# A change to a kernel

A Trainium2 kernel in Tile. Each change is traced through the code before it is run; then its result is given, and at the end why.

## The inputs

From the reference program:

~~~python
D_MODEL = 1024
BATCH = 1
SEQ = 256
DEPTH = 2
EPS = 1e-6
D_FF = 4 * D_MODEL
CONV_CH = D_MODEL // 2
CONV_WIDTH = 31
ATTN_HEAD_DIM = 64
ATTN_HEADS = (D_MODEL // 2) // ATTN_HEAD_DIM
ATTN_WIDTH = ATTN_HEADS * ATTN_HEAD_DIM
MOBA_BLOCK = 256
MOBA_TOP_K = 3
MOBA_Q_CHUNK = 32
AB_IN_WIDTH = 2 * CONV_CH + 3 * ATTN_WIDTH
AB_OUT_WIDTH = CONV_CH + ATTN_WIDTH
LRU_WIDTH = D_MODEL
LRU_HEADS = 8
LRU_BLOCK = LRU_WIDTH // LRU_HEADS
LRU_CONV_WIDTH = 4
LRU_C = 8.0
N_EVEN = (DEPTH + 1) // 2
N_ODD = DEPTH // 2
kernel_name = "hybrid_conformer_moba_rglru_block"
_drawn_inputs = setup_inputs
def setup_inputs(seed: int = 0) -> dict:
    key = jax.random.key(seed)
    ks = iter(jax.random.split(key, 32))
    f32 = jnp.float32
    def nrm(shape, fan_in):
        return jax.random.normal(next(ks), shape, f32) * (fan_in ** -0.5)
    def gain(shape):
        return 1.0 + 0.02 * jax.random.normal(next(ks), shape, f32)
    def bias(shape):
        return 0.01 * jax.random.normal(next(ks), shape, f32)
    x = jax.random.normal(next(ks), (BATCH, SEQ, D_MODEL), f32)
    a_c = jax.random.uniform(next(ks), (N_ODD, LRU_WIDTH), f32, 0.9, 0.999)
    a_base = a_c ** (1.0 / LRU_C)
    lam = jnp.log(a_base) - jnp.log1p(-a_base)
    return {
        "x": x,
        "mix_norm": gain((DEPTH, D_MODEL)),
        "mlp_norm": gain((DEPTH, D_MODEL)),
        "w_up": nrm((DEPTH, D_MODEL, D_FF), D_MODEL),
        "w_down": nrm((DEPTH, D_FF, D_MODEL), D_FF),
        "ab_w_in": nrm((N_EVEN, D_MODEL, AB_IN_WIDTH), D_MODEL),
        "ab_conv_w": nrm((N_EVEN, CONV_WIDTH, CONV_CH), CONV_WIDTH),
        "ab_ln_g": gain((N_EVEN, CONV_CH)),
        "ab_ln_b": bias((N_EVEN, CONV_CH)),
        "ab_w_out": nrm((N_EVEN, AB_OUT_WIDTH, D_MODEL), AB_OUT_WIDTH),
        "c_w_in": nrm((N_ODD, D_MODEL, 2 * LRU_WIDTH), D_MODEL),
        "c_conv_w": nrm((N_ODD, LRU_CONV_WIDTH, LRU_WIDTH), LRU_CONV_WIDTH),
        "c_conv_b": bias((N_ODD, LRU_WIDTH)),
        "c_w_r": nrm((N_ODD, LRU_HEADS, LRU_BLOCK, LRU_BLOCK), LRU_BLOCK),
        "c_b_r": bias((N_ODD, LRU_HEADS, LRU_BLOCK)),
        "c_w_i": nrm((N_ODD, LRU_HEADS, LRU_BLOCK, LRU_BLOCK), LRU_BLOCK),
        "c_b_i": bias((N_ODD, LRU_HEADS, LRU_BLOCK)),
        "c_lambda": lam,
        "c_w_out": nrm((N_ODD, LRU_WIDTH, D_MODEL), LRU_WIDTH),
        "final_norm": gain((D_MODEL,)),
    }
def setup_inputs(seed=0):
    import zlib
    import numpy as np
    out = dict(_drawn_inputs(seed))
    spreads = {}
    factors = {'mix_norm': 2.85,
     'ab_ln_g': 14.1,
     'ab_ln_b': 27.884,
     'c_conv_b': 23.405,
     'c_b_r': 64.0,
     'c_b_i': 81.824,
     'final_norm': 23.476,
     'mlp_norm': 5.207}
    for name, (base, spread) in spreads.items():
        noise = np.random.default_rng([zlib.crc32(name.encode()), seed]).standard_normal(out[name].shape)
        drawn = base * np.exp(spread * noise) if base else spread * noise
        out[name] = __import__('jax').numpy.asarray(drawn.astype(out[name].dtype))
    for name, factor in factors.items():
        out[name] = (out[name] * factor).astype(out[name].dtype)
    return out
~~~

## The kernel

This version passes the check below.

~~~python
from collections import deque
from contextlib import ExitStack
import concourse.bass as bass
import concourse.tile as tile
from concourse import mybir
from concourse._compat import with_exitstack
from concourse.masks import make_identity
F32 = mybir.dt.float32
F32R = mybir.dt.float32r
AF = mybir.ActivationFunctionType
OP = mybir.AluOpType
P = 128
S = 256
D = 1024
KD = D // P
NF = 4096 // P
CONVW = 31
EPS = 1e-6
BIG = 1e30
NRAW = 4
NSPL = 6
LOOK = 3
@with_exitstack
def hybrid_trunk(ctx, tc, x, mix_norm, mlp_norm, w_up, w_down, ab_w_in, ab_conv_w, ab_ln_g, ab_ln_b,
                 ab_w_out, c_w_in, c_conv_w, c_conv_b, c_w_r, c_b_r, c_w_i, c_b_i, c_lambda,
                 c_w_out, final_norm, out):
    nc = tc.nc
    V, A, G, T = nc.vector, nc.scalar, nc.gpsimd, nc.tensor
    consts = ctx.enter_context(tc.tile_pool(name="consts", bufs=1))
    raws = ctx.enter_context(tc.tile_pool(name="raws", bufs=NRAW))
    spl = ctx.enter_context(tc.tile_pool(name="spl", bufs=NSPL))
    act = ctx.enter_context(tc.tile_pool(name="act", bufs=1))
    work = ctx.enter_context(tc.tile_pool(name="work", bufs=2))
    psum = ctx.enter_context(tc.tile_pool(name="psum", bufs=4, space=bass.MemoryType.PSUM))
    ctx.enter_context(tc.manual_schedule(engines={mybir.EngineType.PE,mybir.EngineType.SP}))
    stage = [ExitStack(), None]
    def new_stage(name):
        stage[0].close()
        stage[0] = ExitStack()
        if name:
            stage[1] = stage[0].enter_context(tc.tile_pool(name=name, bufs=1, reuse_waits="tile"))
    def st(tag, shape=(P, S), bufs=1):
        return stage[1].tile(list(shape), F32, name=tag, tag=tag, bufs=bufs)
    new_stage("layer0")
    def bank(tag):
        return psum.tile([P, 512], F32, name="bank" + tag, tag="bank" + tag)
    def wk(tag, shape=(P, S), dt=F32, bufs=2):
        return work.tile(list(shape), dt, name=tag, tag=tag, bufs=bufs)
    pieces, units = [], []
    raw, WH, WL = {}, {}, {}
    at = {"dma": 0, "split": 0}
    share = [0]
    def piece(kind, ap, n):
        pieces.append((kind, ap, n))
        first = len(units)
        for j in range(n):
            units.append((len(pieces) - 1, j))
        return list(range(first, first + n))
    def cols(w, c0, n):
        return piece("k", w.rearrange("(k p) c -> p k c", p=P)[:, :, c0 * P:(c0 + n) * P], n)
    def rows(ap, n=1):
        return piece("r", ap, n)
    def issue(eng=None):
        p = at["dma"]
        if p >= len(pieces):
            return
        kind, ap, n = pieces[p]
        t = raws.tile([P, 2048], F32, name="raw")
        a = ap.shape[1]
        (eng or nc.sync).dma_start(t[:, :n * 1024].rearrange("p (a b) -> p a b", a=a), ap)
        raw[p] = t
        at["dma"] = p + 1
    def split_next(parts=2):
        u = at["split"]
        at["split"] = u + 1
        p, j = units[u]
        kind, _, n = pieces[p]
        if kind == "k":
            src = raw[p][:, :n * 1024].rearrange("p (k c) -> p k c", k=KD)[:, :, j * P:(j + 1) * P]
        else:
            src = raw[p][:, j * 1024:(j + 1) * 1024].rearrange("p (k c) -> p k c", k=KD)
        wh = spl.tile([P, KD, P], F32R, name="wh")
        wl = spl.tile([P, KD, P], F32R, name="wl")
        st = KD // parts
        for h in range(parts):
            s = slice(h * st, (h + 1) * st)
            A.activation(wh[:, s], src[:, s], AF.Copy)
            eng = G if share[0] > (u * parts + h) % 4 else V
            eng.tensor_tensor(wl[:, s], src[:, s], wh[:, s].bitcast(F32), op=OP.subtract)
        WH[u], WL[u] = wh, wl
        if j == n - 1:
            issue()
    spent = set()
    def ahead(u, parts=2):
        while at["split"] <= min(u, len(units) - 1):
            if at["split"] >= NSPL and at["split"] - NSPL not in spent:
                return
            split_next(parts)
    def weights(u):
        ahead(u)
        assert u in WH, u
        spent.add(u)
        return WH[u], WL[u]
    w_in = ab_w_in[0]
    u_gate, u_val, u_q, u_k, u_o = {}, {}, {}, {}, {}
    for c in range(4):
        u_gate[c], = cols(w_in, 4 + c, 1)
        u_val[c], = cols(w_in, c, 1)
    wv = w_in.rearrange("(k p) c -> p k c", p=P)[:, :, 2048:2560]
    u_v = rows(wv[:, 0:4], 2) + rows(wv[:, 4:8], 2)
    for c in (0, 2):
        u_q[c], u_q[c + 1] = cols(w_in, 8 + c, 2)
        u_k[c], u_k[c + 1] = cols(w_in, 12 + c, 2)
    wo = ab_w_out[0].rearrange("(k p) c -> p k c", p=P)
    o_order = [4, 5, 6, 7, 0, 1, 2, 3]
    for i in range(0, 8, 2):
        a = o_order[i]
        u_o[a], u_o[a + 1] = rows(wo[:, a:a + 2], 2)
    def mlp_units(layer):
        up, dn = {}, {}
        wd = w_down[layer].rearrange("(f p) c -> p f c", p=P)
        for f in range(0, NF + 4, 2):
            if f < NF:
                up[f], up[f + 1] = cols(w_up[layer], f, 2)
            if f >= 4:
                dn[f - 4], dn[f - 3] = rows(wd[:, f - 4:f - 2], 2)
        return up, dn
    u_up, u_dn = {}, {}
    u_up[0], u_dn[0] = mlp_units(0)
    u_xr, u_gt, u_co = {}, {}, {}
    for c in range(0, 8, 2):
        u_xr[c], u_xr[c + 1] = cols(c_w_in[0], 8 + c, 2)
        if c == 2:
            u_r, = rows(c_w_r[0].rearrange("h i j -> i h j"))
            u_i, = rows(c_w_i[0].rearrange("h i j -> i h j"))
    for c in range(0, 8, 2):
        u_gt[c], u_gt[c + 1] = cols(c_w_in[0], c, 2)
    wco = c_w_out[0].rearrange("(k p) c -> p k c", p=P)
    for i in range(0, 8, 2):
        u_co[i], u_co[i + 1] = rows(wco[:, i:i + 2], 2)
    u_up[1], u_dn[1] = mlp_units(1)
    xrow = st("xrow", (P, 2, D))
    xsrc = x[0].rearrange("(t p) d -> p t d", p=P)
    nc.sync.dma_start(xrow[:, :, 0:512], xsrc[:, :, 0:512])
    issue(nc.scalar)
    nc.sync.dma_start(xrow[:, :, 512:1024], xsrc[:, :, 512:1024])
    ident = consts.tile([P, P], F32, name="ident")
    make_identity(nc, ident)
    prow = st("prow", (P, P))
    R = lambda ap: ap.rearrange("a (b p) -> (a b) p", p=P)
    small = [("mix", R(mix_norm), 16), ("mlp", R(mlp_norm), 16), ("lng", R(ab_ln_g), 4),
             ("lnb", R(ab_ln_b), 4), ("cw", R(c_conv_w[0]), 32), ("cb", R(c_conv_b), 8),
             ("br", c_b_r[0], 8), ("bi", c_b_i[0], 8), ("lam", R(c_lambda), 8)]
    col0 = {}
    r0 = 0
    V.memset(prow, 0.0)
    for name, ap, n in small:
        (nc.scalar if name == "mix" else G).dma_start(prow[r0:r0 + n, :], ap)
        col0[name] = r0
        r0 += n
    wrow = st("wrow", (P, P))
    V.memset(wrow, 0.0)
    G.dma_start(wrow[:CONVW * 4, :], R(ab_conv_w[0]))
    for _ in range(NRAW - 1):
        issue()
    ones = consts.tile([P, P], F32, name="ones")
    V.memset(ones, 1.0)
    eps_t = consts.tile([P, 1], F32, name="eps")
    V.memset(eps_t, EPS)
    pcol = consts.tile([P, P], F32, name="pcol")
    wcol = consts.tile([P, P], F32, name="wcol")
    def par(name, c):
        i = col0[name] + c
        return pcol[:, i:i + 1]
    def mm3(dst, wpair, k, xpair, first, last):
        wh, wl = wpair
        xh, xl = xpair
        for n, (a, b) in enumerate(((wh, xh), (wh, xl), (wl, xh))):
            T.matmul(dst, lhsT=a[:, k, :], rhs=b, start=first and n == 0, stop=last and n == 2,
                     skip_group_check=True)
    def project(dst, u, xs, order=range(KD)):
        w = weights(u)
        order = list(order)
        for i, k in enumerate(order):
            mm3(dst, w, k, xs[k], i == 0, i == KD - 1)
    def split_act(src, scale, tag, bufs):
        h = wk(tag + "h", dt=F32R, bufs=bufs)
        lo = wk(tag + "l", dt=F32R, bufs=bufs)
        if scale is None:
            A.activation(h, src, AF.Copy)
            V.tensor_tensor(lo, src, h.bitcast(F32), op=OP.subtract)
        else:
            A.activation(h, src, AF.Copy, scale=scale)
            V.scalar_tensor_tensor(lo, src, scale, h.bitcast(F32), op0=OP.mult, op1=OP.subtract)
        return h, lo
    xT = [act.tile([P, S], F32, name=f"xT{k}") for k in range(KD)]
    rstd = act.tile([P, S], F32, name="rstd")
    ssum = act.tile([P, S], F32, name="ssum")
    def residual_chunk(k, acc, gname, g0, xs, first, stats=True):
        V.tensor_tensor(xT[k], acc, xT[k], op=OP.add)
        xs[k] = split_act(xT[k], par(gname, g0 + k), "x", KD)
        if first:
            A.activation(ssum, xT[k], AF.Square)
        else:
            sq = wk("nsq")
            A.activation(sq, xT[k], AF.Square)
            G.tensor_tensor(ssum, ssum, sq, op=OP.add)
    def finish_norm():
        b = bank("b")
        T.matmul(b[:, :S], lhsT=ones, rhs=ssum, start=True, stop=True)
        A.activation(rstd, b[:, :S], AF.Sqrt, scale=1.0 / D, bias=eps_t)
        V.reciprocal(rstd, rstd)
    bgq = deque()
    def pump(ns):
        while bgq and ns > 0:
            cost, fn = bgq.popleft()
            fn()
            ns -= cost
    xs = {}
    tb = bank("b")
    for k in range(KD):
        b = bank("a")
        for t in range(2):
            T.transpose(b[:, t * P:(t + 1) * P], xrow[:, t, k * P:(k + 1) * P], ident)
        if k == 0:
            T.transpose(tb[:, :P], prow, ident)
            V.tensor_copy(pcol, tb[:, :P])
        V.tensor_copy(xT[k], b[:, :S])
        xs[k] = split_act(xT[k], par("mix", k), "x", KD)
        if k == 1:
            ahead(0, 4)
    ahead(1, 4)
    scr = st("scr", (P, D))
    rcol = act.tile([P, 2], F32, name="rcol")
    for t in range(2):
        A.activation(scr, xrow[:, t, :], AF.Square, accum_out=rcol[:, t:t + 1])
    A.activation(rcol, rcol, AF.Sqrt, scale=1.0 / D, bias=eps_t)
    V.reciprocal(rcol, rcol)
    diag = st("diag", (P, 2, P))
    for t in range(2):
        V.tensor_scalar(diag[:, t], ident, rcol[:, t:t + 1], None, op0=OP.mult)
    z = st("z", (P, 4, CONVW - 1 + S))
    G.memset(z[:, :, :CONVW - 1], 0.0)
    y = [st(f"y{c}") for c in range(4)]
    ysum = st("ysum")
    dist = st("dist", (P, 384))
    G.iota(dist[:, :P], pattern=[[-1, P]], base=0, channel_multiplier=1,
           allow_small_or_imprecise_dtypes=True)
    G.iota(dist[:, P:], pattern=[[-1, 2 * P]], base=P, channel_multiplier=1,
           allow_small_or_imprecise_dtypes=True)
    for lo, base in ((0, 0), (2 * P, 0)):
        G.affine_select(dist[:, lo:lo + P], dist[:, lo:lo + P], pattern=[[-1, P]],
                        compare_op=OP.is_ge, fill=BIG, base=base, channel_multiplier=1)
    def conv_tap(c, j):
        src = z[:, c, j:j + S]
        w = wcol[:, j * 4 + c:j * 4 + c + 1]
        if j == 0:
            V.tensor_scalar(y[c], src, w, None, op0=OP.mult)
        else:
            V.scalar_tensor_tensor(y[c], src, w, y[c], op0=OP.mult, op1=OP.add)
    share[0] = 3
    for c in range(4):
        bg = bank("b")
        project(bg[:, :S], u_gate[c], xs)
        if c == 0:
            b = bank("a")
            for t in range(2):
                T.matmul(b[:, t * P:(t + 1) * P], lhsT=ones, rhs=diag[:, t], start=t == 0, stop=True,
                         skip_group_check=True)
            T.transpose(b[:, 256:384], wrow, ident)
            V.tensor_copy(rstd, b[:, :S])
            V.tensor_copy(wcol, b[:, 256:384])
        gt = st("gt", bufs=2)
        V.tensor_tensor(gt, bg[:, :S], rstd, op=OP.mult)
        A.activation(gt, gt, AF.Sigmoid)
        G.tensor_tensor(gt, gt, rstd, op=OP.mult)
        ahead(u_gate[c] + LOOK)
        pump(1400)
        bv = bank("b")
        project(bv[:, :S], u_val[c], xs)
        V.tensor_tensor(z[:, c, CONVW - 1:], bv[:, :S], gt, op=OP.mult)
        for j in range(CONVW):
            bgq.append((340, lambda c=c, j=j: conv_tap(c, j)))
        if c == 1:
            bgq.append((0, lambda: G.tensor_tensor(ysum, y[0], y[1], op=OP.add)))
        elif c > 1:
            bgq.append((0, lambda c=c: G.tensor_tensor(ysum, ysum, y[c], op=OP.add)))
        ahead(u_val[c] + LOOK)
        pump(1400)
    vt = st("vt", (P, 2, 512))
    bv2 = [bank("a"), bank("a")]
    for i, u in enumerate(u_v):
        wh, wl = weights(u)
        wh = wh.rearrange("p (a b) c -> p a (b c)", a=2)
        wl = wl.rearrange("p (a b) c -> p a (b c)", a=2)
        for a in range(2):
            k = 2 * i + a
            xh, xl = xs[k]
            for t in range(2):
                s = slice(t * P, (t + 1) * P)
                for n, (p, q) in enumerate(((xh, wh), (xl, wh), (xh, wl))):
                    T.matmul(bv2[t], lhsT=p[:, s], rhs=q[:, a, :], start=k == 0 and n == 0,
                             stop=k == KD - 1 and n == 2)
        ahead(u + LOOK)
        pump(1600)
    for t in range(2):
        A.activation(vt[:, t, :], bv2[t], AF.Copy, scale=rcol[:, t:t + 1])
    bias = st("bias", (P, 8, 384))
    for h in range(8):
        A.activation(bias[:, h, :], dist, AF.Copy, scale=2.0 ** -(h + 1))
    qT = [st(f"qT{c}") for c in range(4)]
    kT = [st(f"kT{c}") for c in range(4)]
    ms = {}
    pT, oB = {}, {}
    def proj_qk(u, dst, scale):
        b = bank("b")
        project(b[:, :S], u, xs)
        V.scalar_tensor_tensor(dst, b[:, :S], scale, rstd, op0=OP.mult, op1=OP.mult)
        ahead(u + LOOK)
    pr = {}
    def scores(h):
        c, r = divmod(h, 2)
        r = slice(64 * r, 64 * r + 64)
        b = bank("b")
        T.matmul(b[:, :P], lhsT=qT[c][r, :P], rhs=kT[c][r, :P], start=True, stop=True)
        T.matmul(b[:, P:384], lhsT=qT[c][r, P:], rhs=kT[c][r, :], start=False, stop=True,
                 skip_group_check=True)
        lg = st("lg", (P, 384), bufs=2)
        mn = wk("mn", (P, 2), bufs=4)
        den = wk("den", (P, 2), bufs=4)
        for t, s in enumerate((slice(0, P), slice(P, 384))):
            V.tensor_tensor_reduce(lg[:, s], b[:, s], bias[:, h, s], 1.0, 3.0e38, op0=OP.add, op1=OP.min,
                                   accum_out=mn[:, t:t + 1])
        for t, s in enumerate((slice(0, P), slice(P, 384))):
            A.activation(lg[:, s], lg[:, s], AF.Exp, scale=-1.0, bias=mn[:, t:t + 1],
                         accum_out=den[:, t:t + 1])
        V.reciprocal(den, den)
        for t, s in enumerate((slice(0, P), slice(P, 384))):
            V.tensor_scalar(lg[:, s], lg[:, s], den[:, t:t + 1], None, op0=OP.mult)
        pr[h] = lg
    def probs_t(h):
        b = bank("b")
        for i in range(3):
            T.transpose(b[:, i * P:(i + 1) * P], pr[h][:, i * P:(i + 1) * P], ident)
        t = st("pT", (P, 384), bufs=3)
        V.tensor_copy(t, b[:, :384])
        pT[h] = t
    mx = {}
    def pv(h):
        c, r = divmod(h, 2)
        if r == 0:
            oB[c] = bank("a" if c < 3 else "b")
        o = oB[c][64 * r:64 * r + 64]
        vs = slice(64 * h, 64 * h + 64)
        T.matmul(o[:, :S], lhsT=vt[:, 0, vs], rhs=pT[h][:, :S], start=True, stop=False)
        T.matmul(o[:, P:S], lhsT=vt[:, 1, vs], rhs=pT[h][:, S:384], start=False, stop=True)
        if r == 1:
            hh = wk("mh", dt=F32R, bufs=KD)
            ll = wk("ml", dt=F32R, bufs=KD)
            of = st("of", bufs=2)
            A.activation(of, oB[c][:, :S], AF.Copy)
            A.activation(hh, of, AF.Copy)
            V.tensor_tensor(ll, of, hh.bitcast(F32), op=OP.subtract)
            mx[4 + c] = (hh, ll)
    def ln_mean():
        b = bank("b")
        T.matmul(b[:, :S], lhsT=ones, rhs=ysum, start=True, stop=True)
        mean = st("mean")
        A.activation(mean, b[:, :S], AF.Copy, scale=1.0 / 512)
        for c in range(4):
            V.tensor_tensor(y[c], y[c], mean, op=OP.subtract)
            if c == 0:
                A.activation(ysum, y[c], AF.Square)
            else:
                sq = wk("nsq")
                A.activation(sq, y[c], AF.Square)
                G.tensor_tensor(ysum, ysum, sq, op=OP.add)
    def ln_out():
        b = bank("b")
        T.matmul(b[:, :S], lhsT=ones, rhs=ysum, start=True, stop=True)
        rs = st("mean")
        A.activation(rs, b[:, :S], AF.Sqrt, scale=1.0 / 512, bias=eps_t)
        V.reciprocal(rs, rs)
        for c in range(4):
            V.tensor_tensor(y[c], y[c], rs, op=OP.mult)
            A.activation(y[c], y[c], AF.Silu, scale=par("lng", c), bias=par("lnb", c))
        for c in range(4):
            mx[c] = split_act(y[c], None, "m", KD)
    BG = 1600
    proj_qk(u_q[0], qT[0], -0.125)
    pump(BG)
    proj_qk(u_k[0], kT[0], 1.0)
    pump(BG)
    proj_qk(u_q[1], qT[1], -0.125)
    pump(BG)
    scores(0)
    proj_qk(u_k[1], kT[1], 1.0)
    pump(600)
    scores(1)
    probs_t(0)
    proj_qk(u_q[2], qT[2], -0.125)
    pump(600)
    scores(2)
    probs_t(1)
    pv(0)
    proj_qk(u_k[2], kT[2], 1.0)
    pump(600)
    scores(3)
    probs_t(2)
    pv(1)
    proj_qk(u_q[3], qT[3], -0.125)
    pump(600)
    scores(4)
    probs_t(3)
    pv(2)
    proj_qk(u_k[3], kT[3], 1.0)
    pump(600)
    scores(5)
    probs_t(4)
    pv(3)
    def accumulators():
        t = [bank("a") for _ in range(4)]
        return [t[c // 2][:, (c % 2) * S:(c % 2 + 1) * S] for c in range(KD)]
    def out_rows(accs, u, xp, first):
        w = weights(u)
        for c in range(KD):
            for n, (a, b) in enumerate(((w[0], xp[0]), (w[0], xp[1]), (w[1], xp[0]))):
                T.matmul(accs[c], lhsT=a[:, c, :], rhs=b, start=first and n == 0 and c % 2 == 0,
                         stop=False, skip_group_check=True)
    def out_cols(accs, us, xps, done):
        ws = [weights(u) for u in us]
        for c0 in range(0, KD, 2):
            for c in (c0, c0 + 1):
                for i, (w, xp) in enumerate(zip(ws, xps)):
                    for n, (a, b) in enumerate(((w[0], xp[0]), (w[0], xp[1]), (w[1], xp[0]))):
                        T.matmul(accs[c], lhsT=a[:, c, :], rhs=b, start=False,
                                 stop=n == 2 and i == len(us) - 1, skip_group_check=True)
            done(c0)
            done(c0 + 1)
    def next_norm(accs, gname, g0, new):
        def done(c):
            residual_chunk(c, accs[c], gname, g0, new, c == 0)
        return done
    scores(6)
    probs_t(5)
    pv(4)
    pv(5)
    pump(1e9)
    accs = accumulators()
    out_rows(accs, u_o[4], mx[4], True)
    ahead(u_o[4] + LOOK)
    scores(7)
    probs_t(6)
    ln_mean()
    out_rows(accs, u_o[5], mx[5], False)
    ahead(u_o[5] + LOOK)
    probs_t(7)
    pv(6)
    pv(7)
    ln_out()
    out_rows(accs, u_o[6], mx[6], False)
    ahead(u_o[6] + LOOK)
    out_rows(accs, u_o[7], mx[7], False)
    ahead(u_o[3])
    xs = {}
    out_cols(accs, [u_o[c] for c in range(4)], [mx[c] for c in range(4)], next_norm(accs, "mlp", 0, xs))
    def mlp(layer, xs, last):
        LAG = 3
        TAIL = 3
        hid = {}
        accs = None
        for f in range(NF + LAG):
            if f < NF:
                b = bank("b")
                project(b[:, :S], u_up[layer][f], xs)
                if f == 0:
                    finish_norm()
                t = wk("relu")
                V.scalar_tensor_tensor(t, b[:, :S], 0.0, rstd, op0=OP.max, op1=OP.mult)
                A.activation(t, t, AF.Square)
                hid[f] = split_act(t, None, "f", LAG + 3)
                ahead(u_up[layer][f] + LOOK)
            d = f - LAG
            if d < 0 or d >= NF - TAIL:
                continue
            if d == 0:
                accs = accumulators()
            u = u_dn[layer][d]
            if last:
                down_rows(accs, u, hid[d], d)
            else:
                out_rows(accs, u, hid[d], d == 0)
            ahead(u + LOOK)
        fs = range(NF - TAIL, NF)
        return accs, [u_dn[layer][f] for f in fs], [hid[f] for f in fs]
    accs, us, hs = mlp(0, xs, False)
    xs = {}
    out_cols(accs, us, hs, next_norm(accs, "mix", KD, xs))
    new_stage("layer1")
    spx = st("spx", (P, 3, KD))
    lamc = pcol[:, col0["lam"]:col0["lam"] + KD]
    e, s2, sp = spx[:, 0], spx[:, 1], spx[:, 2]
    A.activation(e, lamc, AF.Abs)
    A.activation(e, e, AF.Exp, scale=-1.0)
    V.tensor_scalar(s2, e, 2.0, None, op0=OP.add)
    V.reciprocal(s2, s2)
    V.tensor_tensor(e, e, s2, op=OP.mult)
    V.tensor_tensor(s2, e, e, op=OP.mult)
    V.memset(sp, 1.0 / 17)
    for n in range(15, 0, -2):
        V.tensor_tensor(sp, sp, s2, op=OP.mult)
        V.tensor_scalar(sp, sp, 1.0 / n, None, op0=OP.add)
    V.tensor_tensor(sp, sp, e, op=OP.mult)
    V.tensor_scalar(e, lamc, -1.0, 0.0, op0=OP.mult, op1=OP.max)
    V.scalar_tensor_tensor(sp, sp, 2.0, e, op0=OP.mult, op1=OP.add)
    V.tensor_scalar(e, sp, -8.0, None, op0=OP.mult)
    V.tensor_scalar(s2, sp, 8.0, None, op0=OP.mult)
    neg8, pos8 = e, s2
    xc, xcs, gi, gr, hseq = {}, {}, {}, {}, {}
    def xr_chunk(c, first):
        b = bank("b")
        project(b[:, :S], u_xr[c], xs)
        if first:
            finish_norm()
        xp = st("xp", (P, 3 + S), 2)
        G.memset(xp[:, :3], 0.0)
        V.tensor_tensor(xp[:, 3:], b[:, :S], rstd, op=OP.mult)
        t = st(f"xc{c}")
        V.tensor_scalar(t, xp[:, 0:S], par("cw", c), par("cb", c), op0=OP.mult, op1=OP.add)
        for j in range(1, 4):
            V.scalar_tensor_tensor(t, xp[:, j:j + S], par("cw", j * KD + c), t, op0=OP.mult, op1=OP.add)
        xc[c] = t
        xcs[c] = split_act(t, None, "m", KD)
        ahead(u_xr[c] + LOOK)
    wri = {}
    def gates(c):
        if not wri:
            for n, u in (("r", u_r), ("i", u_i)):
                wri[n] = weights(u)
        b = bank("b")
        for n, name in enumerate("ri"):
            w = wri[name]
            for m, (p, q) in enumerate(((w[0], xcs[c][0]), (w[0], xcs[c][1]), (w[1], xcs[c][0]))):
                T.matmul(b[:, n * S:(n + 1) * S], lhsT=p[:, c, :], rhs=q, start=n == 0 and m == 0,
                         stop=m == 2, skip_group_check=True)
        r = st("gr", bufs=4)
        i = st("gi", bufs=4)
        A.activation(r, b[:, :S], AF.Sigmoid, bias=par("br", c))
        A.activation(i, b[:, S:], AF.Sigmoid, bias=par("bi", c))
        gr[c], gi[c] = r, i
    def recur_a(c):
        a = st("ga", bufs=4)
        A.activation(a, gr[c], AF.Exp, scale=neg8[:, c:c + 1])
        A.activation(gr[c], gr[c], AF.Tanh, scale=pos8[:, c:c + 1])
        a2 = st("a2", bufs=2)
        G.tensor_tensor(a2, a, a, op=OP.mult)
        V.scalar_tensor_tensor(gr[c], a2, 1.0, gr[c], op0=OP.add, op1=OP.mult)
        G.tensor_tensor(gi[c], gi[c], xc[c], op=OP.mult)
        ga[c] = a
    ga = {}
    def recur_b(c):
        A.activation(gr[c], gr[c], AF.Sqrt)
    def recur_c(c):
        V.tensor_tensor(gi[c], gi[c], gr[c], op=OP.mult)
        V.tensor_tensor_scan(xc[c], ga[c], gi[c], 0.0, op0=OP.mult, op1=OP.add)
    ym = {}
    def gate_chunk(c):
        b = bank("b")
        project(b[:, :S], u_gt[c], xs)
        g = st("gg", bufs=8)
        V.tensor_tensor(g, b[:, :S], rstd, op=OP.mult)
        ym[c] = g
        ahead(u_gt[c] + LOOK)
    def gate_out(c):
        A.activation(ym[c], ym[c], AF.Gelu_apprx_tanh)
        V.tensor_tensor(ym[c], ym[c], xc[c], op=OP.mult)
        mx[c] = split_act(ym[c], None, "m", KD)
    mx = {}
    for c in range(4):
        xr_chunk(c, c == 0)
    for c in range(3):
        gates(c)
    xr_chunk(4, False)
    gates(3)
    for c in range(4):
        recur_a(c)
    xr_chunk(5, False)
    for c in range(4):
        recur_b(c)
    for c in range(4):
        recur_c(c)
    xr_chunk(6, False)
    xr_chunk(7, False)
    gates(4)
    gates(5)
    gate_chunk(0)
    gates(6)
    gates(7)
    for c in range(4, 8):
        recur_a(c)
    gate_chunk(1)
    for c in range(4, 8):
        recur_b(c)
    gate_chunk(2)
    for c in range(4, 8):
        recur_c(c)
    for c in range(3, 8):
        gate_chunk(c)
        gate_out(c - 3)
    for c in range(5, 8):
        gate_out(c)
    accs = accumulators()
    for c in range(4):
        out_rows(accs, u_co[c], mx[c], c == 0)
        ahead(u_co[c] + LOOK)
    xs = {}
    out_cols(accs, [u_co[c] for c in range(4, 8)], [mx[c] for c in range(4, 8)],
             next_norm(accs, "mlp", KD, xs))
    new_stage("tail")
    gfin = st("gfin", (P, D))
    G.dma_start(gfin, bass.AP(tensor=final_norm.tensor, offset=final_norm.offset, ap=[[0, P], [1, D]]))
    def down_mm(accs, w, hp, t, half, first, last):
        s = slice(t * P, (t + 1) * P)
        wv3 = [q.rearrange("p (a b) c -> p a (b c)", a=2)[:, half, :] for q in w]
        for n, (p, q) in enumerate(((hp[0], wv3[0]), (hp[1], wv3[0]), (hp[0], wv3[1]))):
            T.matmul(accs[2 * t + half], lhsT=p[:, s], rhs=q, start=first and n == 0,
                     stop=last and n == 2, skip_group_check=True)
    def down_rows(accs8, u, hp, d):
        banks = accs8
        w = weights(u)
        for t in range(2):
            for half in range(2):
                down_mm(banks, w, hp, t, half, d == 0, False)
        if 4 <= d < 20:
            k, t = divmod(d - 4, 2)
            T.matmul(banks[2 * t + k // 4][:, (k % 4) * P:(k % 4 + 1) * P],
                     lhsT=xT[k][:, t * P:(t + 1) * P], rhs=ident, start=False, stop=False,
                     skip_group_check=True)
    acc2 = accumulators
    accumulators = lambda: [bank("a") for _ in range(4)]
    banks, us, hs = mlp(1, xs, True)
    ws = [weights(u) for u in us]
    fcol = st("fcol", (P, 4, 2))
    o_dst = out[0].rearrange("(t p) d -> p t d", p=P)
    for t in range(2):
        xg = st("xg", (P, D), 2)
        for half in range(2):
            for i in range(len(us)):
                down_mm(banks, ws[i], hs[i], t, half, False, i == len(us) - 1)
            bk = banks[2 * t + half]
            hsl = slice(half * 512, (half + 1) * 512)
            sc = st("fsq", (P, 512))
            A.activation(sc, bk, AF.Square, accum_out=fcol[:, half, t:t + 1])
            V.tensor_tensor(xg[:, hsl], bk, gfin[:, hsl], op=OP.mult)
        V.tensor_tensor(fcol[:, 2, t:t + 1], fcol[:, 0, t:t + 1], fcol[:, 1, t:t + 1], op=OP.add)
        A.activation(fcol[:, 2, t:t + 1], fcol[:, 2, t:t + 1], AF.Sqrt, scale=1.0 / D, bias=eps_t)
        V.reciprocal(fcol[:, 3, t:t + 1], fcol[:, 2, t:t + 1])
        A.activation(xg[:, :512], xg[:, :512], AF.Copy, scale=fcol[:, 3, t:t + 1])
        V.tensor_scalar(xg[:, 512:], xg[:, 512:], fcol[:, 3, t:t + 1], None, op0=OP.mult)
        nc.sync.dma_start(o_dst[:, t, :], xg)
    new_stage(None)
_INS = ['x', 'mix_norm', 'mlp_norm', 'w_up', 'w_down', 'ab_w_in', 'ab_conv_w', 'ab_ln_g', 'ab_ln_b',
        'ab_w_out', 'c_w_in', 'c_conv_w', 'c_conv_b', 'c_w_r', 'c_b_r', 'c_w_i', 'c_b_i', 'c_lambda',
        'c_w_out', 'final_norm']
_OUTS = [((1, 256, 1024), 'float32')]
def kernel(**inputs):
    import numpy as _np
    import concourse.bacc as _bacc
    import concourse.tile as _tile
    from concourse import mybir as _mybir
    from concourse.bass_utils import run_bass_kernel_spmd as _run
    nc = _bacc.Bacc("TRN2", target_bir_lowering=False, num_devices=1)
    arrays, args = {}, []
    for name in _INS:
        a = _np.ascontiguousarray(inputs[name])
        arrays[f"in_{name}_dram"] = a
        args.append(nc.dram_tensor(f"in_{name}_dram", a.shape, _mybir.dt.from_np(a.dtype), kind="ExternalInput").ap())
    for i, (shape, dtype) in enumerate(_OUTS):
        dt = _mybir.dt.from_np(_np.dtype(dtype))
        args.append(nc.dram_tensor(f"out_{i}_dram", shape, dt, kind="ExternalOutput").ap())
    with _tile.TileContext(nc) as tc:
        hybrid_trunk(tc, *args)
    r = _run(nc, [arrays], core_ids=[0])
    got = tuple(r.results[0][f"out_{i}_dram"] for i in range(len(_OUTS)))
    return got[0]
~~~

## The check

Each version is built for the chip and then run in the instruction-level simulator with its race detector on. The run must end, and the outputs must be finite and agree with the reference within bounds. A version can fail by a data race, a semaphore race, a deadlock, NaN or inf, wrong values, a read of memory that it has not written, or a refusal by the build. The simulator fills memory that was never written with NaN and refuses most reads of bytes that still belong to an earlier tile. Tile gives a tile its slot at its first write; tiles of one tag take their slots in the order in which the code first writes them, while other ready work may be reordered; a deadlock over slots is found when the kernel is built.

## Change 1, to the kernel above

~~~diff
--- before.py
+++ after.py
@@ -18,8 +18,10 @@
 EPS = 1e-6
 BIG = 1e30
 NRAW = 4
-NSPL = 6
+NSPL = 8
 LOOK = 3
+WARM = (8, 2, 6)
+MLP_SHARE = 1
 @with_exitstack
 def hybrid_trunk(ctx, tc, x, mix_norm, mlp_norm, w_up, w_down, ab_w_in, ab_conv_w, ab_ln_g, ab_ln_b,
                  ab_w_out, c_w_in, c_conv_w, c_conv_b, c_w_r, c_b_r, c_w_i, c_b_i, c_lambda,
@@ -60,16 +62,19 @@
         return piece("k", w.rearrange("(k p) c -> p k c", p=P)[:, :, c0 * P:(c0 + n) * P], n)
     def rows(ap, n=1):
         return piece("r", ap, n)
-    def issue(eng=None):
+    def issue(part=None):
         p = at["dma"]
         if p >= len(pieces):
             return
         kind, ap, n = pieces[p]
-        t = raws.tile([P, 2048], F32, name="raw")
         a = ap.shape[1]
-        (eng or nc.sync).dma_start(t[:, :n * 1024].rearrange("p (a b) -> p a b", a=a), ap)
-        raw[p] = t
-        at["dma"] = p + 1
+        lo, hi = part or (0, a)
+        if lo == 0:
+            raw[p] = raws.tile([P, 2048], F32, name="raw")
+        dst = raw[p][:, :n * 1024].rearrange("p (a b) -> p a b", a=a)
+        nc.sync.dma_start(dst[:, lo:hi], ap[:, lo:hi])
+        if hi == a:
+            at["dma"] = p + 1
     def split_next(parts=2):
         u = at["split"]
         at["split"] = u + 1
@@ -139,34 +144,43 @@
     for i in range(0, 8, 2):
         u_co[i], u_co[i + 1] = rows(wco[:, i:i + 2], 2)
     u_up[1], u_dn[1] = mlp_units(1)
+    prologue = ExitStack()
+    prologue.enter_context(tc.manual_schedule())
     xrow = st("xrow", (P, 2, D))
     xsrc = x[0].rearrange("(t p) d -> p t d", p=P)
     nc.sync.dma_start(xrow[:, :, 0:512], xsrc[:, :, 0:512])
-    issue(nc.scalar)
+    mrow = st("mrow", (16, P))
+    R = lambda ap: ap.rearrange("a (b p) -> (a b) p", p=P)
+    nc.scalar.dma_start(mrow, R(mix_norm))
+    issue((0, 4))
     nc.sync.dma_start(xrow[:, :, 512:1024], xsrc[:, :, 512:1024])
-    ident = consts.tile([P, P], F32, name="ident")
-    make_identity(nc, ident)
-    prow = st("prow", (P, P))
-    R = lambda ap: ap.rearrange("a (b p) -> (a b) p", p=P)
-    small = [("mix", R(mix_norm), 16), ("mlp", R(mlp_norm), 16), ("lng", R(ab_ln_g), 4),
-             ("lnb", R(ab_ln_b), 4), ("cw", R(c_conv_w[0]), 32), ("cb", R(c_conv_b), 8),
-             ("br", c_b_r[0], 8), ("bi", c_b_i[0], 8), ("lam", R(c_lambda), 8)]
-    col0 = {}
-    r0 = 0
-    V.memset(prow, 0.0)
-    for name, ap, n in small:
-        (nc.scalar if name == "mix" else G).dma_start(prow[r0:r0 + n, :], ap)
-        col0[name] = r0
-        r0 += n
-    wrow = st("wrow", (P, P))
-    V.memset(wrow, 0.0)
-    G.dma_start(wrow[:CONVW * 4, :], R(ab_conv_w[0]))
-    for _ in range(NRAW - 1):
-        issue()
+    issue((4, 8))
+    issue((0, 4))
+    issue((4, 8))
+    issue()
+    issue()
     ones = consts.tile([P, P], F32, name="ones")
     V.memset(ones, 1.0)
     eps_t = consts.tile([P, 1], F32, name="eps")
     V.memset(eps_t, EPS)
+    sqrt_warm = consts.tile([P, 1], F32, name="sqrt_warm")
+    A.activation(sqrt_warm, eps_t, AF.Sqrt)
+    ident = consts.tile([P, P], F32, name="ident")
+    make_identity(nc, ident)
+    prow = st("prow", (P, P))
+    small = [("mlp", R(mlp_norm), 16), ("lng", R(ab_ln_g), 4),
+             ("lnb", R(ab_ln_b), 4), ("cw", R(c_conv_w[0]), 32), ("cb", R(c_conv_b), 8),
+             ("br", c_b_r[0], 8), ("bi", c_b_i[0], 8), ("lam", R(c_lambda), 8)]
+    col0 = {"mix": 0}
+    r0 = 16
+    G.memset(prow, 0.0)
+    wrow = st("wrow", (P, P))
+    G.memset(wrow, 0.0)
+    nc.sync.dma_start(wrow[:CONVW * 4, :], R(ab_conv_w[0]))
+    for name, ap, n in small:
+        nc.sync.dma_start(prow[r0:r0 + n, :], ap)
+        col0[name] = r0
+        r0 += n
     pcol = consts.tile([P, P], F32, name="pcol")
     wcol = consts.tile([P, P], F32, name="wcol")
     def par(name, c):
@@ -196,18 +210,25 @@
     xT = [act.tile([P, S], F32, name=f"xT{k}") for k in range(KD)]
     rstd = act.tile([P, S], F32, name="rstd")
     ssum = act.tile([P, S], F32, name="ssum")
-    def residual_chunk(k, acc, gname, g0, xs, first, stats=True):
+    sumb = act.tile([P, S], F32, name="sumb")
+    def residual_chunk(k, acc, gname, g0, xs):
         V.tensor_tensor(xT[k], acc, xT[k], op=OP.add)
         xs[k] = split_act(xT[k], par(gname, g0 + k), "x", KD)
-        if first:
+        if k == 0:
             A.activation(ssum, xT[k], AF.Square)
+        elif k == KD - 2:
+            A.activation(sumb, xT[k], AF.Square)
         else:
             sq = wk("nsq")
             A.activation(sq, xT[k], AF.Square)
-            G.tensor_tensor(ssum, ssum, sq, op=OP.add)
+            if k < KD - 2:
+                G.tensor_tensor(ssum, ssum, sq, op=OP.add)
+            else:
+                V.tensor_tensor(sumb, sumb, sq, op=OP.add)
     def finish_norm():
         b = bank("b")
-        T.matmul(b[:, :S], lhsT=ones, rhs=ssum, start=True, stop=True)
+        T.matmul(b[:, :S], lhsT=ones, rhs=ssum, start=True, stop=False)
+        T.matmul(b[:, :S], lhsT=ones, rhs=sumb, start=False, stop=True)
         A.activation(rstd, b[:, :S], AF.Sqrt, scale=1.0 / D, bias=eps_t)
         V.reciprocal(rstd, rstd)
     bgq = deque()
@@ -216,29 +237,54 @@
             cost, fn = bgq.popleft()
             fn()
             ns -= cost
+    warm = bank("b")
+    def keep_warm(n):
+        for _ in range(n):
+            T.matmul(warm[:, :P], lhsT=ones, rhs=ones, start=True, stop=True)
+    keep_warm(WARM[0])
     xs = {}
-    tb = bank("b")
-    for k in range(KD):
-        b = bank("a")
+    xb = {}
+    T.transpose(warm[:, :16], mrow, ident[:16, :16])
+    V.tensor_copy(pcol[:, :16], warm[:, :16])
+    def x_transpose(k):
+        xb[k] = bank("a")
         for t in range(2):
-            T.transpose(b[:, t * P:(t + 1) * P], xrow[:, t, k * P:(k + 1) * P], ident)
-        if k == 0:
-            T.transpose(tb[:, :P], prow, ident)
-            V.tensor_copy(pcol, tb[:, :P])
-        V.tensor_copy(xT[k], b[:, :S])
-        xs[k] = split_act(xT[k], par("mix", k), "x", KD)
+            T.transpose(xb[k][:, t * P:(t + 1) * P], xrow[:, t, k * P:(k + 1) * P], ident)
+        V.tensor_copy(xT[k], xb[k][:, :S])
+    share[0] = 4
+    for k in range(4):
+        x_transpose(k)
+        if k:
+            xs[k - 1] = split_act(xT[k - 1], par("mix", k - 1), "x", KD)
         if k == 1:
-            ahead(0, 4)
-    ahead(1, 4)
+            split_next(4)
+    bg0, bv0 = bank("b"), bank("b")
+    wg0, wv0 = weights(u_gate[0]), None
+    for k in range(4, KD + 4):
+        if k < KD:
+            x_transpose(k)
+        if k <= KD:
+            xs[k - 1] = split_act(xT[k - 1], par("mix", k - 1), "x", KD)
+        if k == 4:
+            split_next(4)
+            wv0 = weights(u_val[0])
+        mm3(bg0[:, :S], wg0, k - 4, xs[k - 4], k == 4, k == KD + 3)
+        if k >= 6:
+            mm3(bv0[:, :S], wv0, k - 6, xs[k - 6], k == 6, False)
+    for k in range(6, KD):
+        mm3(bv0[:, :S], wv0, k, xs[k], False, k == KD - 1)
+    ahead(u_gate[1])
     scr = st("scr", (P, D))
     rcol = act.tile([P, 2], F32, name="rcol")
     for t in range(2):
-        A.activation(scr, xrow[:, t, :], AF.Square, accum_out=rcol[:, t:t + 1])
+        V.tensor_tensor_reduce(scr, xrow[:, t, :], xrow[:, t, :], 1.0, 0.0, op0=OP.mult, op1=OP.add,
+                               accum_out=rcol[:, t:t + 1])
     A.activation(rcol, rcol, AF.Sqrt, scale=1.0 / D, bias=eps_t)
     V.reciprocal(rcol, rcol)
     diag = st("diag", (P, 2, P))
     for t in range(2):
         V.tensor_scalar(diag[:, t], ident, rcol[:, t:t + 1], None, op0=OP.mult)
+    prologue.close()
     z = st("z", (P, 4, CONVW - 1 + S))
     G.memset(z[:, :, :CONVW - 1], 0.0)
     y = [st(f"y{c}") for c in range(4)]
@@ -258,10 +304,16 @@
             V.tensor_scalar(y[c], src, w, None, op0=OP.mult)
         else:
             V.scalar_tensor_tensor(y[c], src, w, y[c], op0=OP.mult, op1=OP.add)
-    share[0] = 3
+    vg = {0: (bg0, bv0)}
+    vg[1] = (bank("b"), bank("b"))
+    project(vg[1][0][:, :S], u_gate[1], xs)
+    ahead(u_gate[1] + LOOK)
     for c in range(4):
-        bg = bank("b")
-        project(bg[:, :S], u_gate[c], xs)
+        if c > 1:
+            vg[c] = (bank("b"), bank("b"))
+            project(vg[c][0][:, :S], u_gate[c], xs)
+            ahead(u_gate[c] + LOOK)
+        bg, bv = vg[c]
         if c == 0:
             b = bank("a")
             for t in range(2):
@@ -274,10 +326,13 @@
         V.tensor_tensor(gt, bg[:, :S], rstd, op=OP.mult)
         A.activation(gt, gt, AF.Sigmoid)
         G.tensor_tensor(gt, gt, rstd, op=OP.mult)
-        ahead(u_gate[c] + LOOK)
-        pump(1400)
-        bv = bank("b")
-        project(bv[:, :S], u_val[c], xs)
+        if c > 0:
+            project(bv[:, :S], u_val[c], xs)
+            ahead(u_val[c] + LOOK)
+        if c == 2:
+            b = bank("a")
+            T.transpose(b[:, :P], prow, ident)
+            V.tensor_copy(pcol[:, 16:], b[:, 16:P])
         V.tensor_tensor(z[:, c, CONVW - 1:], bv[:, :S], gt, op=OP.mult)
         for j in range(CONVW):
             bgq.append((340, lambda c=c, j=j: conv_tap(c, j)))
@@ -285,8 +340,6 @@
             bgq.append((0, lambda: G.tensor_tensor(ysum, y[0], y[1], op=OP.add)))
         elif c > 1:
             bgq.append((0, lambda c=c: G.tensor_tensor(ysum, ysum, y[c], op=OP.add)))
-        ahead(u_val[c] + LOOK)
-        pump(1400)
     vt = st("vt", (P, 2, 512))
     bv2 = [bank("a"), bank("a")]
     for i, u in enumerate(u_v):
@@ -302,7 +355,6 @@
                     T.matmul(bv2[t], lhsT=p[:, s], rhs=q[:, a, :], start=k == 0 and n == 0,
                              stop=k == KD - 1 and n == 2)
         ahead(u + LOOK)
-        pump(1600)
     for t in range(2):
         A.activation(vt[:, t, :], bv2[t], AF.Copy, scale=rcol[:, t:t + 1])
     bias = st("bias", (P, 8, 384))
@@ -336,14 +388,14 @@
                          accum_out=den[:, t:t + 1])
         V.reciprocal(den, den)
         for t, s in enumerate((slice(0, P), slice(P, 384))):
-            V.tensor_scalar(lg[:, s], lg[:, s], den[:, t:t + 1], None, op0=OP.mult)
+            A.activation(lg[:, s], lg[:, s], AF.Copy, scale=den[:, t:t + 1])
         pr[h] = lg
     def probs_t(h):
         b = bank("b")
         for i in range(3):
             T.transpose(b[:, i * P:(i + 1) * P], pr[h][:, i * P:(i + 1) * P], ident)
         t = st("pT", (P, 384), bufs=3)
-        V.tensor_copy(t, b[:, :384])
+        A.activation(t, b[:, :384], AF.Copy)
         pT[h] = t
     mx = {}
     def pv(h):
@@ -386,35 +438,26 @@
             A.activation(y[c], y[c], AF.Silu, scale=par("lng", c), bias=par("lnb", c))
         for c in range(4):
             mx[c] = split_act(y[c], None, "m", KD)
-    BG = 1600
     proj_qk(u_q[0], qT[0], -0.125)
-    pump(BG)
     proj_qk(u_k[0], kT[0], 1.0)
-    pump(BG)
     proj_qk(u_q[1], qT[1], -0.125)
-    pump(BG)
     scores(0)
     proj_qk(u_k[1], kT[1], 1.0)
-    pump(600)
     scores(1)
     probs_t(0)
     proj_qk(u_q[2], qT[2], -0.125)
-    pump(600)
     scores(2)
     probs_t(1)
     pv(0)
     proj_qk(u_k[2], kT[2], 1.0)
-    pump(600)
     scores(3)
     probs_t(2)
     pv(1)
     proj_qk(u_q[3], qT[3], -0.125)
-    pump(600)
     scores(4)
     probs_t(3)
     pv(2)
     proj_qk(u_k[3], kT[3], 1.0)
-    pump(600)
     scores(5)
     probs_t(4)
     pv(3)
@@ -439,7 +482,7 @@
             done(c0 + 1)
     def next_norm(accs, gname, g0, new):
         def done(c):
-            residual_chunk(c, accs[c], gname, g0, new, c == 0)
+            residual_chunk(c, accs[c], gname, g0, new)
         return done
     scores(6)
     probs_t(5)
@@ -467,18 +510,23 @@
     def mlp(layer, xs, last):
         LAG = 3
         TAIL = 3
-        hid = {}
+        hid, held = {}, []
         accs = None
+        share[0] = MLP_SHARE
         for f in range(NF + LAG):
             if f < NF:
                 b = bank("b")
                 project(b[:, :S], u_up[layer][f], xs)
-                if f == 0:
+                held.append((f, b))
+                if f == 1:
                     finish_norm()
-                t = wk("relu")
-                V.scalar_tensor_tensor(t, b[:, :S], 0.0, rstd, op0=OP.max, op1=OP.mult)
-                A.activation(t, t, AF.Square)
-                hid[f] = split_act(t, None, "f", LAG + 3)
+                if f >= 1:
+                    for g, b in held:
+                        t = wk("relu")
+                        V.scalar_tensor_tensor(t, b[:, :S], 0.0, rstd, op0=OP.max, op1=OP.mult)
+                        A.activation(t, t, AF.Square)
+                        hid[g] = split_act(t, None, "f", LAG + 3)
+                    held = []
                 ahead(u_up[layer][f] + LOOK)
             d = f - LAG
             if d < 0 or d >= NF - TAIL:
@@ -517,11 +565,13 @@
     V.tensor_scalar(s2, sp, 8.0, None, op0=OP.mult)
     neg8, pos8 = e, s2
     xc, xcs, gi, gr, hseq = {}, {}, {}, {}, {}
-    def xr_chunk(c, first):
+    def xr_proj(c):
         b = bank("b")
         project(b[:, :S], u_xr[c], xs)
-        if first:
-            finish_norm()
+        ahead(u_xr[c] + LOOK)
+        return b
+    def xr_chunk(c, b=None):
+        b = b or xr_proj(c)
         xp = st("xp", (P, 3 + S), 2)
         G.memset(xp[:, :3], 0.0)
         V.tensor_tensor(xp[:, 3:], b[:, :S], rstd, op=OP.mult)
@@ -531,7 +581,6 @@
             V.scalar_tensor_tensor(t, xp[:, j:j + S], par("cw", j * KD + c), t, op0=OP.mult, op1=OP.add)
         xc[c] = t
         xcs[c] = split_act(t, None, "m", KD)
-        ahead(u_xr[c] + LOOK)
     wri = {}
     def gates(c):
         if not wri:
@@ -576,29 +625,35 @@
         V.tensor_tensor(ym[c], ym[c], xc[c], op=OP.mult)
         mx[c] = split_act(ym[c], None, "m", KD)
     mx = {}
-    for c in range(4):
-        xr_chunk(c, c == 0)
-    for c in range(3):
-        gates(c)
-    xr_chunk(4, False)
+    share[0] = 3
+    b0, b1 = xr_proj(0), xr_proj(1)
+    finish_norm()
+    xr_chunk(0, b0)
+    xr_chunk(1, b1)
+    xr_chunk(2)
+    xr_chunk(3)
+    gates(0)
+    gates(1)
+    xr_chunk(4)
+    gates(2)
     gates(3)
+    xr_chunk(5)
     for c in range(4):
         recur_a(c)
-    xr_chunk(5, False)
     for c in range(4):
         recur_b(c)
+    xr_chunk(6)
     for c in range(4):
         recur_c(c)
-    xr_chunk(6, False)
-    xr_chunk(7, False)
+    xr_chunk(7)
     gates(4)
     gates(5)
     gate_chunk(0)
     gates(6)
+    gate_chunk(1)
     gates(7)
     for c in range(4, 8):
         recur_a(c)
-    gate_chunk(1)
     for c in range(4, 8):
         recur_b(c)
     gate_chunk(2)
~~~

### Trace

1. The diff in order.
 - `NSPL` goes from 6 to 8, which touches pool `spl`, tags `wh` and `wl`.
 - `issue` takes a part, so a raw tile can be filled by two sync DMAs.
 - The prologue enters `tc.manual_schedule()`. It adds `mrow` (16, P) and `sqrt_warm`, and `prow` and `wrow` are cleared on G and loaded from sync.
 - `sumb` is added, and `finish_norm` becomes two matmuls.
 - `warm` takes a "b" bank. The x transposes are staged, with `bg0` and `bv0` projected inside the prologue.
 - The sum of squares moves to V, and the gate/value loop is restructured over `vg`.
 - `pcol[:, 16:]` is filled at c == 2.
 - All pumps go except `pump(1e9)`.
 - Two attention copies move to A.
 - The MLP holds two banks before `finish_norm`.
 - Layer 1 gets `xr_proj` and a new order.

2. `NSPL`, in bytes per partition. One `wh` is [P, 8, 128] at 4 bytes, which is 4096, and `wl` is the same. Eight pairs take 65536, where six took 49152. Does the growth of 16384 fit? The total has to be formed.

3. Pools that stay open for the whole kernel:
 - consts: `ident`, `ones`, `pcol`, `wcol` at 512 each make 2048, plus two small tiles, about 64.
 - raws: 4 x 8192 = 32768.
 - spl: 65536.
 - act: eight `xT` 8192, `rstd`, `ssum`, `sumb` 3072, `rcol` about 32, so 11296.
 - work: `xh`/`xl` 16 x 1024 = 16384; `mh`/`ml` 16384; `fh`/`fl` with `LAG + 3` = 6 each 12288; `nsq` 2048; `relu` 2048; `mn` and `den` about 256. Sum 49408.
 Together: 2112 + 32768 + 65536 + 11296 + 49408 = 161120.

4. Stage `layer0`, open from `new_stage("layer0")` until `new_stage("layer1")`, which comes after `mlp(0, xs, False)`:
 - `xrow` 8192, `mrow`, `prow`, `wrow` 1536, `scr` 4096, `diag` 1024: 14848.
 - `z` 4 x 286 x 4 = 4576, `y` 4096, `ysum` 1024, `dist` 1536: 11232, running 26080.
 - `gt` 2048, `vt` 4096, `bias` 8 x 384 x 4 = 12288, `qT` and `kT` 8192: 26624, running 52704.
 - `lg` 3072, `pT` 4608, `of` 2048, `mean` 1024: 10752, running 63456.
 Total after the change: 161120 + 63456 = 224576 bytes.

5. The limit. The Trainium skill gives 224 KiB active per partition on trn2 and about 208 KiB usable after the 16 KiB descriptor scratch, so 212992. The new total is 11584 above that. Could the count be wrong? The old total is the new one less 16384 (`spl`), 1024 (`sumb`), 512 (`mrow`) and 32 (`sqrt_warm`): 206624, which fits and agrees with a passing kernel. Short tiles such as `mrow` still cost their bytes on every partition.

6. Could tags share bytes to save 11.6 KB? Without `offset=`, which `st` does not pass, only tiles of one tag share slots; different tags have their own, and the stage pool is one pool with a default of `bufs=1` per tag. `xrow` and `scr` die early, but nothing printed closes their pool before layer 1. The `work` pool belongs to `ctx`, so the `fh`/`fl` slots coexist with `layer0`. Could the scratch be given up? `G.dma_start(gfin, ...)` still issues from GpSimd, so software descriptors are still in use. `Bacc(...)` is built with no argument that shrinks it. The overflow stands on the printed lines.

7. Prologue data. `issue((0, 4))` creates the raw tile and leaves `at["dma"]` alone; `issue((4, 8))` completes it, since `hi == a` with a = 8 for "k" pieces. Two pieces in halves plus two whole ones fill four slots. `mrow` is loaded whole, and its transpose with `ident[:16, :16]` gives [128, 16], copied to `pcol[:, :16]` before `par("mix", 0)`. Both mix layers lie in columns 0 to 15.

8. `prow` rows: r0 runs from 16 through 16, 4, 4, 32, 8, 8, 8, 8 more to 104. G's memset covers the rest, so the c == 2 transpose reads nothing unwritten. `lng`, `mlp` and the later parameters are read after that copy.

9. Prologue projection. At k = 4, `xs[0]` feeds `bg0`; `xs[3]` is made in that same trip. At k = 8, `xs[7]` is made and `xs[4]` used; k = 11 ends with `xs[7]`, stop set. `bv0` runs 0 to 5 at k = 6 to 11, then 6 and 7 in the tail loop. The groups are in separate banks, so neither start flag clears the other's bits.

10. "b" banks: `warm`, `bg0`, `bv0`, `vg[1][0]` fill four; `vg[1][1]` is first written at c = 1, after `warm` has been copied out. For c = 2 the gate bank can follow the read of `bg0`, and the value bank that of `bv0`. First writes keep the tile order, so no cycle shows.

11. `finish_norm` adds `sumb` to `ssum`: k = 0 to 5 go to `ssum`, 6 starts `sumb`, 7 is added by V. All eight chunks are counted once. In `mlp`, f = 0 and 1 are held, `finish_norm` takes a third "b" bank, and both drain before f = 2. `hid` with six buffers covers the lag of three.

12. Layer 1: `wri` stays in use until `gates(7)`, so two of eight pairs are pinned. PE needs `u_gt[0]` and `u_gt[1]` before `gates(7)`; six other pairs serve these. `u_gt[2]` is consumed only afterwards. The order looks acyclic.

13. New operands: `V.tensor_tensor_reduce` reads two SBUF views of `xrow` starting at the same partition; `A.activation(t, b[:, :384])` reads PSUM, which ScalarE may. `conv_tap` work now all runs at `pump(1e9)`, still before `ln_mean`, so `ysum` is written in time.

14. Weighing: the data flow, banks and weight order close. The space of `layer0` does not: 224576 bytes against about 212992, and it is met on every schedule while slots are laid out, before any simulation. The residual doubt is how the unseen allocator counts pools or its reserve, since the sum would fit in the full 229376. The forecast is a build refusal for lack of SBUF space.

Verdict before the run: the build refuses it (chance of passing: 20 in 100).

### Result

The version was refused by the build.

~~~text
ValueError: Not enough space for pool "layer0" with 61.96875 kb per partition, max_allocated=0 in MemoryType.SB. There was 50.5 kb per partition left
  Pool allocated at kernel.py:43
  line 737, in kernel: hybrid_trunk(tc, *args)
~~~

## Trying a fix

Steps 4 to 6 found this. Their 63456 bytes are the message's 61.96875 kb for pool "layer0"; against 50.5 kb left, 11744 bytes are missing. Of step 6's early-dying tiles, `xrow` can lend its tag to `bias` and `scr` to `vt`, which saves 8192 + 4096 = 12288 and keeps `NSPL = 8`.

~~~diff
--- before.py
+++ after.py
@@ -341,5 +341,5 @@
         elif c > 1:
             bgq.append((0, lambda c=c: G.tensor_tensor(ysum, ysum, y[c], op=OP.add)))
-    vt = st("vt", (P, 2, 512))
+    vt = st("scr", (P, 2, 512))
     bv2 = [bank("a"), bank("a")]
     for i, u in enumerate(u_v):
@@ -358,5 +358,5 @@
     for t in range(2):
         A.activation(vt[:, t, :], bv2[t], AF.Copy, scale=rcol[:, t:t + 1])
-    bias = st("bias", (P, 8, 384))
+    bias = st("xrow", (P, 8, 384))
     for h in range(8):
         A.activation(bias[:, h, :], dist, AF.Copy, scale=2.0 ** -(h + 1))
~~~

Tag `xrow` grows to 12288 bytes, and `bias` and `vt` lose slots of their own, so `layer0` takes 51168 bytes of 51712: 544 spare. The last uses of `xrow` and `scr` are the prologue's reductions and transposes, before either new tile is written, so the slot waits close no cycle. The open risk is a fault hidden behind the refusal: nested manual schedules, bank order, or pinned gate weights in layer 1. Chance of passing: 80 in 100.

The patched version passed the check.

The run confirms the patch: `layer0` fits with `bias` in the `xrow` slot and `vt` in the `scr` slot, no cycle closes, and nothing behind the refusal fails; the patched version was not run on a chip. It cures the fault. In return `bias` now waits for the prologue's last reads of `xrow`. `vt` waits for nothing new: its writes already need `rcol`, which the reductions that write `scr` produce. `NSPL = 6` would also save enough, but takes back part of the change.

## Why change 1 failed

A pool must fit whole in what the open pools leave, by the message, and by step 6 each tag, without `offset=`, keeps its own slots in it, even for dead tiles, until the pool closes. Before the change, six `wh` and `wl` pairs and the absence of `sumb`, `mrow` and `sqrt_warm` left enough room for that, so nothing had to share.

On a chip. The build refuses this version, so no program exists and nothing reaches a chip.

The trace in hindsight. The forecast was right. Steps 2 to 6 decided it: the `layer0` sum in step 4 equals the message's figure exactly, and the overrun of 11584 in step 5 is 160 bytes from the message's. Step 3 or the limit in step 5 is 160 bytes off: step 3 has 161120 for the other pools, and 208 KiB less the space left gives 161280, if the limit is 212992. The printed lines do not show where the 160 bytes lie. The refusal settles step 14's doubt about the unseen allocator. Step 6 asked whether tags could share: without `offset=` different tags do not, but the patched version gives dead and later tiles one tag, and that is enough. The data flow, banks and order of steps 7 to 13 were not run in the refused version; the patched version, which leaves those lines alone except for the two tags, passed.

To carry over. When a change raises a buffer count such as `NSPL` or adds tiles, add up every pool open at the same time in bytes per partition, and check which stage pools keep dead tiles alive at the peak; a later tile can take a dead tile's tag.
